# A change to a kernel

A Trainium2 kernel in raw Bass. Each change is traced through the code before it is run; then its result is given, and at the end why.

## The inputs

From the reference program:

~~~python
D_MODEL = 2048
BATCH = 1
SEQ = 128
DEPTH = 1
DEC_BATCH = 1
DEC_SEQ = 512
PAST_LEN = 128
GRID_W = 64
RET_HEADS = 8
RET_DK = 128
RET_DV = 128
D_RET = RET_HEADS * RET_DV
HG_HEADS = 8
HG_DK = 128
HG_DV = 128
D_HG = HG_HEADS * HG_DV
D_MIX = D_RET + D_HG
N_IN_PARTS = 9
D_IN = N_IN_PARTS * 1024
CHUNK = 64
ROPE_BASE = 10000.0
EPS = 1e-6
kernel_name = 'bidir_retention_hgrn2_hybrid_step'
F32 = jnp.float32
_drawn_inputs = setup_inputs
def setup_inputs(seed: int = 0) -> dict:
    key = jax.random.key(seed)
    ks = jax.random.split(key, 20)
    nrm = jax.random.normal
    state_ret_shape = (DEC_BATCH, DEPTH, RET_HEADS, RET_DK, RET_DV)
    state_hg_shape = (DEC_BATCH, DEPTH, HG_HEADS, HG_DK, HG_DV)
    base_decay = jnp.log(2.0 ** (-5.0 - jnp.arange(RET_HEADS, dtype=F32)))
    return {
        'x_prompt': nrm(ks[0], (BATCH, SEQ, D_MODEL), F32),
        'x_sample': nrm(ks[1], (DEC_BATCH, DEC_SEQ, D_MODEL), F32),
        'state_ret_fwd': nrm(ks[2], state_ret_shape, F32),
        'state_ret_bwd': nrm(ks[3], state_ret_shape, F32),
        'state_hgrn_fwd': nrm(ks[4], state_hg_shape, F32),
        'state_hgrn_bwd': nrm(ks[5], state_hg_shape, F32),
        'c': nrm(ks[6], (DEC_BATCH, D_MODEL), F32),
        'c_ctx': nrm(ks[7], (D_MODEL,), F32),
        'norm_w': 1.0 + 0.02 * nrm(ks[8], (DEPTH, D_MODEL), F32),
        'w_ada': 0.5 * D_MODEL ** -0.5 * nrm(ks[9], (DEPTH, D_MODEL, 3 * D_MODEL), F32),
        'b_ada': 0.02 * nrm(ks[10], (DEPTH, 3 * D_MODEL), F32),
        'w_in': D_MODEL ** -0.5 * nrm(ks[11], (DEPTH, D_MODEL, D_IN), F32),
        'ret_decay': base_decay[None, None, :] + 0.1 * nrm(ks[12], (DEPTH, 2, RET_HEADS), F32),
        'hg_lower_bounds': 0.1 * nrm(ks[13], (2, DEPTH + 1, D_HG), F32),
        'hg_norm_w': 1.0 + 0.02 * nrm(ks[14], (DEPTH, HG_DV), F32),
        'w_out': D_MIX ** -0.5 * nrm(ks[15], (DEPTH, D_MIX, D_MODEL), F32),
        'final_norm_w': 1.0 + 0.02 * nrm(ks[16], (D_MODEL,), F32),
    }
def setup_inputs(seed=0):
    import zlib
    import numpy as np
    out = dict(_drawn_inputs(seed))
    spreads = {}
    factors = {'state_hgrn_fwd': 5.947, 'state_hgrn_bwd': 6.983, 'hg_norm_w': 8.0, 'final_norm_w': 2.905}
    for name, (base, spread) in spreads.items():
        noise = np.random.default_rng([zlib.crc32(name.encode()), seed]).standard_normal(out[name].shape)
        drawn = base * np.exp(spread * noise) if base else spread * noise
        out[name] = __import__('jax').numpy.asarray(drawn.astype(out[name].dtype))
    for name, factor in factors.items():
        out[name] = (out[name] * factor).astype(out[name].dtype)
    return out
~~~

## The kernel

This version passes the check below. Parts that the changes do not touch are left out, as marked.

~~~python
from contextlib import ExitStack
import concourse.bass as bass
from concourse import mybir
P = 128
D_MODEL = 2048
KT = D_MODEL // P
CTX, LAT = 128, 512
T = CTX + LAT
TILES = T // P
HALF = T // 2
HEADS = 8
PARTS = 9
# ... lines 13 to 19 left out
CHUNKS = 2 * PARTS
# ... lines 21 to 26 left out
QUAD = P // 4
# ... lines 28 to 37 left out
SINGLE_CHUNKS = 2 * SINGLES
ADA_PIECES = SINGLES + (KT - SINGLES) // WK
X_SPANS = ((0, 4), (4, 8), (8, 12), (12, 14), (14, 16))
X_LOADS = len(X_SPANS)
# ... lines 42 to 50 stand in the diff
WARM = 12
PE_SQUARES = (1, 3, 5, 7, 9, 11, 15)
DVE_SQUARES = (0, 2, 4, 6, 8, 10, 12, 13, 14)
VECS = 6 * HEADS + P + 3 * KT
# ... lines 55 to 72 left out
C_ONES = P + 4
C_SEL = C_ONES + P
NSTART = C_SEL + QUAD
# ... lines 76 to 82 left out
def layer(nc, x_prompt, x_sample, s_ret_f, s_ret_b, s_hg_f, s_hg_b, c, c_ctx,
# ... lines 84 to 86 left out
    with ctx:
# ... lines 88 to 92 left out
            def at(self, h, k=None):
                return self.each * h + (self.each if k is None else k)
        def due(signal, h, k=None):
            value = signal.at(h, k)
            return not isinstance(value, int) or value > 0
# ... lines 98 to 108 left out
        gate_out = sb("gate_out", [P, GATE_HALF])
        hq_next = sb("hq_next", [P, T])
        ps = ctx.enter_context(nc.psum_tensor("ps", [P, 8, 512], F32))
        gate_dram = nc.dram_tensor("gate_scratch", (GATE_BLOCKS, 2 * 2, GATE_HALF), F32).ap()
# ... lines 113 to 115 left out
        ones, sel = con[:, C_ONES:C_ONES + P], con[:, C_SEL:C_SEL + QUAD]
# ... lines 117 to 157 left out
        S = cols(8 * P).rearrange("p (s t d) -> p s t d", s=2, t=4)
# ... lines 159 to 213 left out
        g_landed = [Signal(f"g_landed{j}", 16 * GATE_CHUNKS // GATE_SLOTS) for j in range(GATE_SLOTS)]
        g_step, g_sum, g_copied, g_io = Signal("g_step", GATE_STEPS), Signal("g_sum"), Signal("g_copied"), Signal("g_io", 2 * 16)
        h_norm, h_mod, h_hi, h_lo = Signal("h_norm"), Signal("h_mod"), Signal("h_hi"), Signal("h_lo")
        landed = [Signal(f"landed{j}", 16 * CHUNKS // 3) for j in range(3)]
        wt_hi, wt_lo, wt_used = Signal("wt_hi", CHUNKS), Signal("wt_lo", CHUNKS), Signal("wt_used", CHUNKS)
# ... lines 219 to 225 left out
        r_sT = Signal("r_sT", 2)
        r_sq, r_state, r_rms, r_scaled, r_gated = Signal("r_sq"), Signal("r_state"), Signal("r_rms", 2), Signal("r_scaled", 2), Signal("r_gated")
        r_high, r_low = Signal("r_high"), Signal("r_low")
# ... lines 229 to 238 left out
        h_kltok, h_state = Signal("h_kltok"), Signal("h_state")
        h_S = Signal("h_S", 3)
        xq, xa, xe = Signal("xq", LEVELS), Signal("xa", LEVELS), Signal("xe", LEVELS)
        lq, la = Signal("lq", LEVELS), Signal("la", PRODUCTS)
        h_sT = Signal("h_sT", PRODUCTS)
# ... lines 244 to 259 left out
        A, BB, C, DD = 4, 5, 6, 7
# ... lines 261 to 267 left out
        def ada_bank(piece):
            return C + piece % 2
# ... lines 270 to 282 left out
        def out_bank(nb, t):
            return ((0, 1, 2, 3, BB), (A, C, DD, 0, 1))[nb % 2][t]
        def ctx_scores(following, product):
            if following is None:
                return ps[:, BB if product <= 2 else DD, 0:P]
            return ps[:, DD, P:2 * P] if product < 4 else ps[:, DD, product % 2 * P:(product % 2 + 1) * P]
        def scores_bank(following, product):
            return C if following is not None and product in (5, 7) else A
# ... lines 291 to 298 left out
        def query_banks(h):
            return slice(A, C + 1, 2) if first_head(h) else slice(0, 2)
        ctx_tokens = kl_tokens[:, 0:WIDE]
        def ctx_columns(following):
            return ps[:, DD, 0:P] if following is not None else ps[:, DD, P:2 * P]
# ... lines 304 to 310 left out
        def gate_block(h):
            return h - GATE_FROM
# ... lines 313 to 318 left out
        def _(sp):
# ... lines 320 to 322 left out
                sp.dma_start(ada_raw[:, c % ADA_SLOTS, :], w_mod[c]).then_inc(a_landed[c % ADA_SLOTS].sem, 16)
            def load_gate(h, c):
                b, slot = gate_block(h), c % GATE_SLOTS
# ... lines 326 to 333 stand in the diff
                             ).then_inc(g_landed[slot].sem, 16)
            sp.dma_start(c_raw[:, 0, :], c_ctx.rearrange("(p k) -> p k", k=KT)).then_inc(c_in.sem, 16)
            sp.dma_start(c_raw[:, 1, :], c[0].rearrange("(p k) -> p k", k=KT)).then_inc(c_in.sem, 16)
# ... lines 337 to 340 left out
            def load(h, n):
                if n < 3:
                    if not (isinstance(h, int) and h == 0):
                        if due(wt_lo, h - 1, CHUNKS + n - 2):
                            sp.wait_ge(wt_lo.sem, wt_lo.at(h - 1, CHUNKS + n - 2))
                else:
                    if due(wt_lo, h, n - 2):
                        sp.wait_ge(wt_lo.sem, wt_lo.at(h, n - 2))
# ... lines 349 to 354 left out
            def items(n, h, prev):
# ... lines 356 to 359 left out
                if n == 6 and h is not None:
                    if prev is None:
                        sp.wait_ge(h_lo.sem, h_lo.at(KT - 1))
                    if due(pe_ro, h - 1):
# ... lines 364 to 366 left out
                if n == 8 and prev is not None:
                    sp.wait_ge(r_low.sem, r_low.at(prev))
                    sp.dma_start(o_hi_dram[bass.ds(prev, 1)].rearrange("h d t -> (h d) t"), o_one).then_inc(r_stored.sem, 16)
                    sp.dma_start(o_lo_dram[bass.ds(prev, 1)].rearrange("h d t -> (h d) t"), o_two).then_inc(r_stored.sem, 16)
                    store_states(prev, n_hg_f, n_hg_b, hst, h_state, h_state_stored)
# ... lines 372 to 379 left out
                if n == 17 and h is not None:
                    if due(pe_ho, h - 1):
# ... lines 382 to 384 left out
                    for s, old, at in ((0, s_hg_f, 0), (1, s_hg_b, 3)):
                        sp.dma_start(S[:, s, at, :], old[0, 0, bass.ds(h, 1)].rearrange("h d v -> (h d) v")).then_inc(h_S0.sem, 16)
                if n == 17 and prev is not None:
# ... lines 388 to 400 stand in the diff
                load_ada(c_)
                if c_ in chunks:
                    load(0, chunks[c_])
# ... lines 404 to 408 left out
            load(0, 9)
            sp.dma_start(con[:, C_RESET:NCONST], consts[:, C_RESET:NCONST]).then_inc(reset_in.sem, 16)
            load(0, 10)
# ... lines 412 to 421 stand in the diff
                if kt < HEADS:
                    sp.wait_ge(r_stored.sem, r_stored.at(last - 1))
                else:
# ... lines 425 to 427 left out
            def load_w_out(m):
                nb, j = min(m // WCHUNKS, OUT_BLOCKS - 1), m % WCHUNKS
                if m < 3:
                    sp.wait_ge(wt_lo.sem, wt_lo.at(last, CHUNKS - 2 + m))
# ... lines 432 to 448 left out
            store_states(last, n_hg_f, n_hg_b, hst, h_state, h_state_stored)
# ... lines 450 to 459 left out
            sp.wait_ge(g_io.sem, g_io.at(GATE_BLOCKS - 1))
# ... lines 461 to 496 left out
        def _(act):
# ... lines 498 to 500 left out
            for k in range(KT):
                j = [span[1] > k for span in X_SPANS].index(True)
                act.wait_ge(x_landed[j].sem, x_landed[j].at(0))
                if k >= SQUARES:
                    if k - SQUARES in PE_SQUARES:
                        act.wait_ge(x_total.sem, x_total.at(PE_SQUARES.index(k - SQUARES)))
                    else:
                        act.wait_ge(x_sum.sem, x_sum.at(max(DVE_SQUARES.index(k - SQUARES) - 1, 0)))
                act.activation(x_squares[:, k % SQUARES, :], x_in[:, k, :], ACT.Square).then_inc(x_sq.sem, 1)
            def split(h, n):
                act.wait_ge(landed[n % 3].sem, landed[n % 3].at(h, 16 * (n // 3 + 1)))
                if n >= 2:
                    if due(wt_used, h, n - 1):
                        act.wait_ge(wt_used.sem, wt_used.at(h, n - 1))
                elif not (isinstance(h, int) and h == 0):
                    if due(wt_used, h - 1, CHUNKS + n - 1):
                        act.wait_ge(wt_used.sem, wt_used.at(h - 1, CHUNKS + n - 1))
                act.activation(w_hi[:, n % 2, :], raw[:, n % 3, :], ACT.Copy).then_inc(wt_hi.sem, 1)
# ... lines 519 to 546 left out
            def group_columns(h):
                for s in range(2):
                    act.wait_ge(pe_group.sem, pe_group.at(h, s + 1))
                    if due(pe_hkl, h - 1):
# ... lines 551 to 553 left out
                if due(r_qdec, h - 1):
                    act.wait_ge(r_qdec.sem, r_qdec.at(h - 1))
                act.activation(rq[:, P:T], ps[:, GROUP_BANKS[2], :], ACT.Copy).then_inc(r_q.sem, 1)
                act.wait_ge(pe_group.sem, pe_group.at(h, 4))
                if due(pe_ru, h - 1):
                    act.wait_ge(pe_ru.sem, pe_ru.at(h - 1))
                act.activation(rk[:, P:T], ps[:, GROUP_BANKS[3], :], ACT.Copy, scale=DK_SCALE).then_inc(r_k.sem, 1)
            def context_group(h):
                act.wait_ge(wt_used.sem, wt_used.at(h, group_end(h)))
                if due(pe_hu, h - 1):
                    act.wait_ge(pe_hu.sem, pe_hu.at(h - 1))
                act.activation(ctx_tokens[:, 0:3 * P], ps[:, BB, 0:3 * P], ACT.Copy)
                act.activation(ctx_tokens[:, 3 * P:4 * P], ps[:, BB, 3 * P:4 * P], ACT.Copy, scale=DK_SCALE).then_inc(ctx_copied.sem, 1)
            def context_columns(h):
# ... lines 568 to 570 left out
                act.activation(rq[:, 0:P], ps[:, A, tile_cols(2)], ACT.Copy)
                act.activation(rk[:, 0:P], ps[:, A, tile_cols(3)], ACT.Copy).then_inc(ctx_copied.sem, 1)
            def queries(h):
                act.wait_ge(wt_used.sem, wt_used.at(h, query_chunk(h) + QUERY_CHUNKS))
                act.activation(halves(hq_next[:, :]), ps[:, query_banks(h), 0:HALF], ACT.Copy).then_inc(h_q.sem, 1)
            def tokens_first(h):
                act.wait_ge(pe_tok.sem, pe_tok.at(h, 1))
                if due(h_gated, h - 1):
                    act.wait_ge(h_gated.sem, h_gated.at(h - 1))
                act.activation(tok[:, 1:3, :], ps[:, 0:2, :], ACT.Copy).then_inc(tok_act.sem, 1)
            def tokens_context(h):
                act.wait_ge(wt_used.sem, wt_used.at(h))
                act.activation(tok[:, 0, :], ps[:, BB, :], ACT.Copy).then_inc(tok_act.sem, 1)
            def retention_gate(h):
                act.wait_ge(tok_act.sem, tok_act.at(h))
                act.wait_ge(tok_dve.sem, tok_dve.at(h))
                if due(h_stored, h - 1):
# ... lines 588 to 591 left out
            def retention_states(h):
                act.wait_ge(pe_ru.sem, pe_ru.at(h))
                if due(r_state_stored, h - 1):
                    act.wait_ge(r_state_stored.sem, r_state_stored.at(h - 1))
                act.activation(rst[:, 0, :], ps[:, C, 3 * P:4 * P], ACT.Copy)
                act.activation(rst[:, 1, :], ps[:, DD, 3 * P:4 * P], ACT.Copy).then_inc(r_state.sem, 1)
            def retention_norm(h, latent, context):
# ... lines 599 to 608 left out
                for t in range(TILES):
                    o = ps[:, latent, tile_cols(t - 1)] if t else ps[:, context, 0:P]
                    i = act.activation(sT[:, tile_cols(t)], o, ACT.Copy, scale=rms_r[:, t:t + 1])
# ... lines 612 to 614 left out
            def keys(h):
                act.wait_ge(pe_hkl.sem, pe_hkl.at(h))
                act.activation(kltok[:, 0:4, :], tiles(ps[:, C, :]), ACT.Copy)
                act.activation(kltok[:, 4:8, :], tiles(ps[:, DD, :]), ACT.Copy).then_inc(h_kltok.sem, 1)
            def context_states(h):
                act.wait_ge(pe_hu.sem, pe_hu.at(h))
                if due(h_state_stored, h - 1):
                    act.wait_ge(h_state_stored.sem, h_state_stored.at(h - 1))
                act.activation(hst[:, 0, :], ps[:, C, 0:P], ACT.Copy)
                act.activation(hst[:, 1, :], ps[:, DD, 0:P], ACT.Copy).then_inc(h_state.sem, 1)
# ... lines 625 to 629 left out
            def hgrn_norm(h):
                act.wait_ge(pe_ho.sem, pe_ho.at(h))
                for t in range(TILES):
                    o = ps[:, C, tile_cols(t - 1)] if t else ps[:, DD, 0:P]
# ... lines 634 to 639 left out
            def retention_high(h, out, context):
                act.wait_ge(pe_rt.sem, pe_rt.at(h))
                act.activation(out[:, P:T], ps[:, C, :], ACT.Copy)
                act.wait_ge(h_sT.sem, h_sT.at(h, 2))
                return act.activation(out[:, 0:P], context, ACT.Copy)
            def hgrn_high(h, out, context):
                act.wait_ge(pe_ht.sem, pe_ht.at(h))
                act.activation(out[:, P:T], ps[:, A, :], ACT.Copy)
                return act.activation(out[:, 0:P], context, ACT.Copy)
# ... lines 649 to 652 left out
                act.wait_ge(h_klx.sem, h_klx.at(h))
                act.activation(KL, KL, ACT.Exp).then_inc(h_ekl.sem, 1)
            def gate_rows(h):
                b = gate_block(h)
                act.wait_ge(g_sum.sem, g_sum.at(b))
                act.wait_ge(g_io.sem, g_io.at(b, 16))
                act.activation(gate_out[:, :], ps[:, DD, 2 * P:4 * P], ACT.Copy).then_inc(g_copied.sem, 1)
                act.wait_ge(g_copied.sem, g_copied.at(b))
                act.dma_start(gate_dram[bass.ds(b, 1)].rearrange("b q n -> (b q) n"), gate_out[0:P:QUAD, :]).then_inc(g_io.sem, 16)
            def items(n, h, prev):
                if prev is not None:
                    if n == 0:
                        tokens_context(prev)
# ... lines 666 to 695 left out
                if n == 11:
                    act.wait_ge(h_q.sem, h_q.at(h))
                    if due(lq, h - 1):
                        act.wait_ge(lq.sem, lq.at(h - 1))
                        act.wait_ge(pe_level.sem, pe_level.at(h - 1))
                    act.activation(hq, hq_next[:, :], ACT.Copy).then_inc(h_query.sem, 1)
                if n == 13:
# ... lines 703 to 706 left out
                    if due(r_qdec, h - 1):
                        act.wait_ge(r_qdec.sem, r_qdec.at(h - 1))
                    for s in range(2):
                        col = bass.ds(s * HEADS + h, 1)
                        act.activation(kcol[:, s:s + 1], kdec[:, col], ACT.Copy)
# ... lines 712 to 715 left out
                    if due(pe_ho, h - 1):
# ... lines 717 to 719 left out
                if n == 16:
                    act.wait_ge(r_dec.sem, r_dec.at(h))
                    act.wait_ge(pe_rkt.sem, pe_rkt.at(h))
                    for s in range(2):
                        act.activation(ktl[:, s, :, :], tiles(ps[:, A, s * P:(s + 3) * P]), ACT.Copy, scale=kcol[:, s:s + 1])
                    for s in range(2):
                        i = act.activation(kts[:, s, :], ctx_tokens[:, 3 * P:4 * P], ACT.Copy, scale=kcol[:, s:s + 1])
                    i.then_inc(r_kt.sem, 1)
                    scan_factors(h)
# ... lines 729 to 735 stand in the diff
                    if n == 0:
                        if prev is not None:
# ... lines 738 to 751 stand in the diff
                if m >= FIRST_PASS:
                    act.wait_ge(d_tile.sem, d_tile.at(0, min(m - FIRST_PASS + 1, EARLY)))
                elif m >= 2:
# ... lines 755 to 757 left out
                act.activation(out_w(m, 0), tiles(raw[:, m % 3, :]), ACT.Copy).then_inc(d_hi.sem, 1)
# ... lines 759 to 767 left out
            retention_norm(last, C, DD)
# ... lines 769 to 796 left out
            def finish_left(t):
# ... lines 798 to 800 left out
                act.activation(x, x, ACT.Copy, scale=rstd_o[:, t:t + 1]).then_inc(y_left[1].sem, 1)
# ... lines 802 to 821 left out
        def _(dve):
# ... lines 823 to 883 left out
            def split(h, n):
                dve.wait_ge(wt_hi.sem, wt_hi.at(h, n + 1))
                v.tensor_tensor(w_lo[:, n % 2, :], raw[:, n % 3, :], w_hi[:, n % 2, :].bitcast(F32),
                                ALU.subtract).then_inc(wt_lo.sem, 1)
# ... lines 888 to 904 left out
            def modulation(piece):
# ... lines 906 to 909 left out
                columns = ps[:, ada_bank(piece), 0:2 * n * QUAD].rearrange("p (q m) -> p m q", m=QUAD)[:, 0:2, :]
# ... lines 911 to 1009 left out
            def retention_chain(h):
# ... lines 1011 to 1013 left out
                for i in range(3):
                    v.scalar_tensor_tensor(out=rS[:, 0, i + 1, :], in0=rS[:, 0, i, :], scalar=gdec[:, bass.ds(h, 1)],
                                           in1=ps[:, C, tile_cols(i)], op0=ALU.mult, op1=ALU.add)
                    v.scalar_tensor_tensor(out=rS[:, 1, 2 - i, :], in0=rS[:, 1, 3 - i, :], scalar=gdec[:, bass.ds(h + HEADS, 1)],
                                           in1=ps[:, DD, tile_cols(2 - i)], op0=ALU.mult, op1=ALU.add).then_inc(r_S.sem, 1)
# ... lines 1019 to 1039 left out
            def gate_step(h, c):
                b, slot = gate_block(h), c % GATE_SLOTS
                if c == 0:
                    dve.wait_ge(g_io.sem, g_io.at(b, 16))
                dve.wait_ge(g_landed[slot].sem, g_landed[slot].at(b, 16 * (c // GATE_SLOTS + 1)))
                for kk in range(GATE_K):
                    for w in range(2):
                        k = GATE_K * c + kk
                        if k:
                            dve.wait_ge(g_step.sem, g_step.at(b, 2 * k + w - 1))
                        v.scalar_tensor_tensor(out=gate_sums[:, w, :], in0=gate_raw[:, slot, kk * WIDE:(kk + 1) * WIDE],
                                               scalar=c_sig[:, w, k:k + 1], in1=gate_sums[:, w, :],
                                               op0=ALU.mult, op1=ALU.add).then_inc(g_step.sem, 1)
            def differences(h, level):
# ... lines 1054 to 1057 left out
                if due(pe_level, h, level):
# ... lines 1059 to 1063 left out
            def chunk_states(h):
                dve.wait_ge(h_state.sem, h_state.at(h))
                dve.wait_ge(h_S0.sem, h_S0.at(h))
                if due(pe_ho, h - 1):
                    dve.wait_ge(pe_ho.sem, pe_ho.at(h - 1))
                for i in range(3):
                    v.scalar_tensor_tensor(out=S[:, 0, i + 1, :], in0=S[:, 0, i, :], scalar=dec[:, 0, i + 1:i + 2],
                                           in1=ps[:, C, tile_cols(i + 1)], op0=ALU.mult, op1=ALU.add)
                    v.scalar_tensor_tensor(out=S[:, 1, 2 - i, :], in0=S[:, 1, 3 - i, :], scalar=dec[:, 1, 4 - i:5 - i],
                                           in1=ps[:, DD, tile_cols(3 - i)], op0=ALU.mult, op1=ALU.add).then_inc(h_S.sem, 1)
                    dve.wait_ge(h_S.sem, h_S.at(h, i + 1))
            def place(h, following, product):
                scored, placed = pe_level.at(h, (product if following is None else product | 1) + 1), h_sT.at(h, product)
                if not isinstance(h, int):
                    scored, placed = dve.to_reg(scored), dve.to_reg(placed)
                if product:
                    dve.wait_ge(masks_in.sem, masks_in.at(0))
                dve.wait_ge(pe_level.sem, scored)
                out, scores = tiles(hsT[:, P:T]), tiles(ps[:, scores_bank(following, product), :])
                if product == 0:
                    if due(pe_ht, h - 1):
# ... lines 1085 to 1088 left out
                    v.tensor_copy(hsT[:, 0:P], ctx_scores(following, product)).then_inc(h_sT.sem, 1)
                else:
                    dve.wait_ge(h_sT.sem, placed)
                    i = v.copy_predicated(out, mask(product - 1).unsqueeze(1).broadcast_to([P, TILES - 1, P]), scores)
                    if product == 2 and following is not None:
                        i.then_inc(h_sT.sem, 1)
                    v.copy_predicated(hsT[:, 0:P], mask(product - 1), ctx_scores(following, product)).then_inc(h_sT.sem, 1)
            def hgrn_gated(h):
                dve.wait_ge(h_rms.sem, h_rms.at(h, 2))
                dve.wait_ge(h_silu.sem, h_silu.at(h))
                for t in range(TILES):
                    o = ps[:, C, tile_cols(t - 1)] if t else ps[:, DD, 0:P]
# ... lines 1101 to 1103 left out
            def items(n, h, prev):
                if prev is not None:
# ... lines 1106 to 1132 left out
                    if n == 5:
                        dve.wait_ge(r_high.sem, r_high.at(prev))
                        retention_low(o_one_r, o_two_r, ctx_columns(h)).then_inc(r_low.sem, 1)
# ... lines 1136 to 1149 left out
                if n == 12:
# ... lines 1151 to 1155 left out
                    if due(la, h - 1):
# ... lines 1157 to 1162 left out
                    if due(pe_rt, h - 1):
# ... lines 1164 to 1178 left out
                if n == 14:
                    dve.wait_ge(h_log.sem, h_log.at(h, 1))
                    if due(xa, h - 1):
# ... lines 1182 to 1185 left out
                if n == 16:
                    dve.wait_ge(strip_i.sem, strip_i.at(h))
                    dve.wait_ge(pe_rs.sem, pe_rs.at(h))
                    v.tensor_tensor(tiles(sT[:, P:T]), tiles(ps[:, C, :]), strip.unsqueeze(1).broadcast_to([P, TILES - 1, P]),
                                    ALU.mult).then_inc(r_sT.sem, 1)
# ... lines 1191 to 1193 left out
                if n == 16:
# ... lines 1195 to 1199 left out
                    v.tensor_tensor(sT[:, 0:P], ps[:, DD, 0:P], strip, ALU.mult).then_inc(r_sT.sem, 1)
                if n == 17:
                    differences(h, 0)
# ... lines 1203 to 1209 stand in the diff
                    if n == 0:
                        if prev is not None:
# ... lines 1212 to 1225 stand in the diff
                v.tensor_tensor(out_w(m, 1), tiles(raw[:, m % 3, :]), out_w(m, 0).bitcast(F32), ALU.subtract).then_inc(d_lo.sem, 1)
            split_w(0)
            items(CHUNKS - 1, last, None)
# ... lines 1229 to 1271 left out
            def gate_part(m):
# ... lines 1273 to 1279 left out
                if m >= 2:
                    if due(d_ev, 0, m - 1):
# ... lines 1282 to 1349 left out
        def _(pool):
# ... lines 1351 to 1354 left out
            def differences(h, level):
# ... lines 1356 to 1361 left out
                if due(pe_level, h, level):
# ... lines 1363 to 1374 left out
            def key_sum(h):
                pool.wait_ge(h_gate.sem, h_gate.at(h))
                if due(pe_level, h - 1):
                    pool.wait_ge(pe_level.sem, pe_level.at(h - 1))
                g.tensor_tensor(XE[:, 1, 1, :], K[:, 0, :], K[:, 1, :], ALU.add).then_inc(la.sem, 1)
            def items(n, h, prev):
# ... lines 1381 to 1395 left out
                if n == 15:
                    pool.wait_ge(r_dec.sem, r_dec.at(h))
                    pool.wait_ge(roped.sem, roped.at(h))
                    if due(pe_ro, h - 1):
# ... lines 1400 to 1409 left out
            def head(h, prev):
                for n in range(CHUNKS):
                    items(n, h, prev)
            head(0, None)
            head(1, 0)
            with pool.Fori(2, HEADS) as h:
                head(h, h - 1)
# ... lines 1417 to 1433 left out
        def _(pe):
            mm = nc.tensor.matmul
            pe.wait_ge(cs_ready.sem, cs_ready.at(0))
            def ada_chunk(c):
# ... lines 1438 to 1444 left out
                for kk in range(rows):
                    k = first + kk
                    for j in range(per):
                        g, at = (per * kk + j) % 4, (per * kk + j) * ADA_TILE
                        i = mm(ps[g * QUAD:(g + 1) * QUAD, bank, 0:ADA_TILE], cs[:, k, :], ada_raw[:, slot, at:at + ADA_TILE],
                               start=per * k < 4, stop=per * (KT - 1 - k) < 4)
                i.then_inc(a_used.sem, 1)
            def query_slice(h, n, half, kk):
                k, w, banks = half * KC + kk, slice(kk * P, (kk + 1) * P), query_banks(h)
                for step, (wt, x) in enumerate(((w_hi, hT_hi), (w_hi, hT_lo), (w_lo, hT_hi))):
                    for s in range(2):
                        ins = mm(ps[:, (banks.start, banks.stop - 1)[s], 0:HALF], wt[:, n % 2, w], x[:, k, s * HALF:(s + 1) * HALF],
# ... lines 1457 to 1459 left out
            def first_queries(half, slices):
                n = WCHUNKS - 1 if half == 0 else WCHUNKS + 1
                pe.wait_ge(wt_lo.sem, wt_lo.at(0, n + 1))
# ... lines 1463 to 1466 left out
            def modulation_columns(piece):
                pe.wait_ge(row_out.sem, row_out.at(piece))
                if piece < SINGLES:
                    mm(ps[:, ada_bank(piece), 0:P // 2], mod_row, ident[:, 0:P // 2], start=True, stop=False)
                    mm(ps[:, ada_bank(piece), 0:P // 2], mod_row, ident[:, P // 2:P], start=False, stop=True).then_inc(row_tr.sem, 1)
                else:
                    nc.tensor.transpose(ps[:, ada_bank(piece), 0:P], mod_row, ident).then_inc(row_tr.sem, 1)
            def group_part(n, kk, i, k):
                bank, w = GROUP_BANKS[i], slice(kk * WIDE + i * P, kk * WIDE + (i + 1) * P)
                mm(ps[:, bank, :], w_hi[:, n % 2, w], hT_hi[:, k, P:T], start=k == 0, stop=False)
                mm(ps[:, bank, :], w_hi[:, n % 2, w], hT_lo[:, k, P:T], start=False, stop=False)
                return mm(ps[:, bank, :], w_lo[:, n % 2, w], hT_hi[:, k, P:T], start=False, stop=k == KT - 1)
            def group_context(n, kk, k):
                w = slice(kk * WIDE, (kk + 1) * WIDE)
                mm(ps[:, BB, :], hT_hi[:, k, 0:P], w_hi[:, n % 2, w], start=k == 0, stop=False)
                mm(ps[:, BB, :], hT_hi[:, k, 0:P], w_lo[:, n % 2, w], start=False, stop=False)
                return mm(ps[:, BB, :], hT_lo[:, k, 0:P], w_hi[:, n % 2, w], start=False, stop=k == KT - 1)
            def first_group(e, kk, places=range(len(GROUP_PARTS) + 1)):
                k, n = WK * e + kk, first_chunk(e)
                if kk == 0 and places[0] == 0:
                    pe.wait_ge(wt_lo.sem, wt_lo.at(0, n + 1))
# ... lines 1488 to 1499 left out
            def idle(count):
                for _ in range(count):
                    mm(ps[:, 0, 0:P], ones, ones, start=True, stop=True)
            idle(WARM)
            for j in range(len(PE_SQUARES) + 1):
# ... lines 1505 to 1510 left out
                mm(ps[:, A, :], ones, squares[:, P:T], start=j == 0, stop=j == len(PE_SQUARES))
                mm(ps[:, BB, 0:P], ones, squares[:, 0:P], start=j == 0, stop=j == len(PE_SQUARES)).then_inc(x_total.sem, 1)
# ... lines 1513 to 1564 left out
            first_queries(0, range(4, KC))
            first_group(WCHUNKS - 1, 0)
            first_group(WCHUNKS - 1, 1)
            first_queries(1, range(KC))
# ... lines 1569 to 1575 stand in the diff
                           gate_sums[:, w, half * GATE_HALF:(half + 1) * GATE_HALF], start=True, stop=True)
                i.then_inc(g_sum.sem, 1)
            def chunk(h, n):
                half = n % 2
                pe.wait_ge(wt_lo.sem, wt_lo.at(h, n + 1))
                if half == 0:
# ... lines 1582 to 1584 left out
            def group_chunk(h, n):
                j = n - QUERY_CHUNKS
                pe.wait_ge(wt_lo.sem, wt_lo.at(h, n + 1))
# ... lines 1588 to 1601 left out
            def context_transposes(h):
# ... lines 1603 to 1605 left out
                if due(h_sT, h - 1, 7):
# ... lines 1607 to 1610 left out
            def token_chunk(h, n):
                j = n - COLUMN_CHUNKS
                pe.wait_ge(wt_lo.sem, wt_lo.at(h, n + 1))
                for at, t in enumerate((3, 4, 0, 1, 2) if j == 0 else (1, 2, 3, 4, 0)):
# ... lines 1615 to 1623 left out
                    for kk in range(WK):
                        k = WK * j + kk
                        w = slice(kk * WIDE, (kk + 1) * WIDE)
                        mm(out, hT_hi[:, k, tile_cols(t)], w_hi[:, n % 2, w], start=k == 0, stop=False)
                        mm(out, hT_hi[:, k, tile_cols(t)], w_lo[:, n % 2, w], start=False, stop=False)
                        i = mm(out, hT_lo[:, k, tile_cols(t)], w_hi[:, n % 2, w], start=False, stop=k == KT - 1)
# ... lines 1630 to 1633 left out
            def tile_scores(level, out, keys, queries):
                for c_ in range(4):
                    if level == 0:
                        partners = slice(P // 2, P) if c_ < 2 else slice(0, P // 2)
                    else:
                        partner = c_ ^ 1 if level == 1 else c_
                        partners = slice(partner * QUAD, (partner + 1) * QUAD)
                    rows = slice(c_ * QUAD, (c_ + 1) * QUAD)
                    i = mm(out[rows, partners], keys[:, rows], queries[:, partners], start=True, stop=True)
                return i
            def retention_updates(h):
# ... lines 1645 to 1647 left out
                pe.wait_ge(r_sT.sem, r_sT.at(h))
                for s, bank in ((0, C), (1, DD)):
                    for i in range(3):
                        mm(ps[:, bank, tile_cols(i)], ktl[:, s, i, :], rtok[:, 1 + s + i, :], start=True, stop=True)
                    ins = mm(ps[:, bank, 3 * P:4 * P], kts[:, s, :], rtok[:, 0, :], start=True, stop=True)
                ins.then_inc(pe_ru.sem, 1)
            def retention_outputs(h, latent, context):
# ... lines 1655 to 1657 left out
                for t in range(1, TILES):
                    out, at = ps[:, latent, tile_cols(t - 1)], tile_cols(t - 1)
                    mm(out, sT[:, tile_cols(t)], rtok[:, t, :], start=True, stop=False)
                    mm(out, rqd[:, 0, at], rS[:, 0, t - 1, :], start=False, stop=False)
                    mm(out, rqd[:, 1, at], rS[:, 1, t - 1, :], start=False, stop=True)
                mm(ps[:, context, 0:P], sT[:, 0:P], rtok[:, 0, :], start=True, stop=True).then_inc(pe_ro.sem, 1)
            def retention_columns(h, following):
                pe.wait_ge(r_gated.sem, r_gated.at(h))
                pe.wait_ge(h_S.sem, h_S.at(h))
                pe.wait_ge(h_state.sem, h_state.at(h))
                for t in range(1, TILES):
                    nc.tensor.transpose(ps[:, C, tile_cols(t - 1)], sT[:, tile_cols(t)], ident)
                nc.tensor.transpose(ctx_columns(following), sT[:, 0:P], ident).then_inc(pe_rt.sem, 1)
            def key_tokens(h):
# ... lines 1672 to 1674 left out
                for i, t in enumerate((0, 1, 2, 3)):
                    nc.tensor.transpose(ps[:, C, tile_cols(i)], KL[:, 0, tile_cols(t)], ident)
                for i, t in enumerate((0, 2, 3, 4)):
                    ins = nc.tensor.transpose(ps[:, DD, tile_cols(i)], KL[:, 1, tile_cols(t)], ident)
                ins.then_inc(pe_hkl.sem, 1)
            def chunk_updates(h):
                pe.wait_ge(h_kltok.sem, h_kltok.at(h))
                for i, t in enumerate((0, 1, 2, 3)):
                    mm(ps[:, C, tile_cols(i)], kltok[:, i, :], htok[:, t, :], start=True, stop=True)
                for i, t in enumerate((0, 2, 3, 4)):
                    ins = mm(ps[:, DD, tile_cols(i)], kltok[:, 4 + i, :], htok[:, t, :], start=True, stop=True)
                ins.then_inc(pe_hu.sem, 1)
            def level_scores(h, following, product):
                level = product - 1
                pe.wait_ge(la.sem, la.at(h, product + 1))
                if product:
                    pe.wait_ge(lq.sem, lq.at(h, product))
                    q, keys = XE[:, level % 2, 0, :], XE[:, level % 2, 1, :]
                    if following is None or product in (2, 4, 6):
                        pe.wait_ge(h_sT.sem, h_sT.at(h, product))
# ... lines 1695 to 1699 left out
                form = level if product else LEVELS
                for t in range(1, TILES):
                    tile_scores(form, ps[:, scores_bank(following, product), tile_cols(t - 1)], keys[:, tile_cols(t)], q[:, tile_cols(t)])
                if following is not None:
                    if product == 2:
                        pe.wait_ge(r_low.sem, r_low.at(h))
                elif following is None:
                    if product == 0:
                        pe.wait_ge(tok_act.sem, tok_act.at(h))
                    if product == 3:
                        pe.wait_ge(h_S.sem, h_S.at(h))
                        pe.wait_ge(h_state.sem, h_state.at(h))
                    if product == 4:
                        pe.wait_ge(o_lo.sem, o_lo.at(0))
                tile_scores(form, ctx_scores(following, product), keys[:, 0:P], q[:, 0:P]).then_inc(pe_level.sem, 1)
            def hgrn_outputs(h):
                pe.wait_ge(h_sT.sem, h_sT.at(h))
                pe.wait_ge(h_S.sem, h_S.at(h))
                pe.wait_ge(h_qr.sem, h_qr.at(h))
                for t in range(1, TILES):
                    out = ps[:, C, tile_cols(t - 1)]
                    mm(out, hsT[:, tile_cols(t)], htok[:, t, :], start=True, stop=False)
                    mm(out, F[:, 0, tile_cols(t)], S[:, 0, t - 1, :], start=False, stop=False)
                    mm(out, F[:, 1, tile_cols(t)], S[:, 1, t - 1, :], start=False, stop=True)
                mm(ps[:, DD, 0:P], hsT[:, 0:P], htok[:, 0, :], start=True, stop=True).then_inc(pe_ho.sem, 1)
# ... lines 1725 to 1729 left out
            def stage(n, h, prev):
                if n == 11 and prev is None:
                    context_transposes(h)
                if prev is not None:
# ... lines 1734 to 1738 left out
                    if n == 2:
                        chunk_updates(prev)
                    if n == 3:
# ... lines 1742 to 1747 stand in the diff
                    if n == 11:
                        context_transposes(h)
                        hgrn_outputs(prev)
                    if n == 13:
                        pe.wait_ge(ctx_copied.sem, ctx_copied.at(h))
                        hgrn_columns(prev, h)
                if n == 15:
# ... lines 1755 to 1758 left out
                    for t in range(1, TILES):
                        i = mm(ps[:, C, tile_cols(t - 1)], rk[:, tile_cols(t)], rq[:, tile_cols(t)], start=True, stop=True)
                    i.then_inc(pe_rs.sem, 1)
                    if due(h_low, h - 1):
                        pe.wait_ge(h_low.sem, h_low.at(h - 1))
# ... lines 1764 to 1771 stand in the diff
                        (group_chunk if grouped(h, n) else chunk if n < COLUMN_CHUNKS else token_chunk)(h, n)
                    stage(n, h, prev)
            head(0, None)
            head(1, 0)
            for h in range(2, HEADS):
                head(h, h - 1)
            last = HEADS - 1
            def out_tile(nb, m, kk, t, first=0, final=KT - 1):
                k, w = m % WCHUNKS * WK + kk, slice(kk * WIDE // P, (kk + 1) * WIDE // P)
                out, hi, lo = tiles(ps[:, out_bank(nb, t), :]), out_w(m, 0)[:, w, :], out_w(m, 1)[:, w, :]
                mm(out, hT_hi[:, k, tile_cols(t)], hi, start=k == first, stop=False)
                mm(out, hT_hi[:, k, tile_cols(t)], lo, start=False, stop=False)
                return mm(out, hT_lo[:, k, tile_cols(t)], hi, start=False, stop=k == final)
# ... lines 1785 to 1804 left out
            retention_outputs(last, C, DD)
# ... lines 1806 to 1837 left out
            def bank_read(nb, t):
                if nb == 1 and t == 3 or nb == 3 and t == 3:
                    if due(d_ev, nb - 1, 1):
                        pe.wait_ge(d_ev.sem, d_ev.at(nb - 1, 1))
                if nb == 1 and t == 4 or nb == 3 and t == 4:
                    if due(d_ev, nb - 1, 2):
                        pe.wait_ge(d_ev.sem, d_ev.at(nb - 1, 2))
                if nb == 2 and t < 2:
                    if due(d_ev, nb - 1, t + 1):
                        pe.wait_ge(d_ev.sem, d_ev.at(nb - 1, t + 1))
                if nb == 3 and t == 0:
                    if due(d_ev, nb - 2):
# ... lines 1850 to 1901 left out
def _constants():
# ... lines 1903 to 1907 left out
    con[:, C_SEL:C_SEL + QUAD] = p[:, None] % QUAD == np.arange(QUAD)[None, :]
# ... lines 1909 to 1921 left out
    both = slice(C_MASK + P, C_MASK + 2 * P)
# ... lines 1923 to 1926 left out
def _laid_out(inputs):
# ... lines 1928 to 1942 left out
    bias = np.zeros((GATE_BLOCKS, P, WIDE), np.float32)
# ... lines 1944 to 1978 left out
~~~

## The check

Each version is built for the chip and then run in the instruction-level simulator with its race detector on. The run must end, and the outputs must be finite and agree with the reference within bounds. A version can fail by a data race, a semaphore race, a deadlock, NaN or inf, wrong values, a read of memory that it has not written, or a refusal by the build. The simulator fills memory that was never written with NaN and refuses most reads of bytes that still belong to an earlier tile. The race detector takes semaphore waits and drains, with what follows from them, as order. Queue order serves between TensorE's matmuls and transposes, except in the row-tile case below; on another engine it does not order a compute instruction's write after an earlier compute instruction's read, whatever the distance. It also counts as data races, when nothing orders them, two engines on one PSUM bank and 32-partition quadrant, reads included; two matmuls from different row tiles of one tiling mode into one bank and quadrant; and two Pool instructions in which different Q7 cores both read or both write the same 16 partitions, the cores being counted from each operand's start partition. A wait on an engine's compute instruction covers its earlier compute instructions. Most reads of SBUF or PSUM bytes last written under another tensor's name are refused, padding included.

## Change 1, to the kernel above

~~~diff
--- before.py
+++ after.py
@@ -42,9 +42,9 @@
 SQUARES = 4
 GATE_BLOCKS, GATE_SLOTS = 4, 2
 GATE_FROM = 2
-GATE_PLACES = (2, 3, 5, 7, 9, 12, 14, 15)
-GATE_LOADS = (3, 4, 6, 8, 9, 11, 13, 16)
-GATE_CHUNKS = len(GATE_PLACES)
+GATE_BEGIN, GATE_END = (12, 13, 14, 15), (2, 3, 5, 7)
+BEGIN_LOADS, END_LOADS = (11, 12, 15, 16), (3, 4, 6, 8)
+GATE_CHUNKS = len(GATE_BEGIN) + len(GATE_END)
 GATE_K = KT // GATE_CHUNKS
 GATE_STEPS = 2 * KT
 GATE_HALF = WIDE // 2
@@ -326,8 +326,10 @@
                 if c >= GATE_SLOTS:
                     sp.wait_ge(g_step.sem, g_step.at(b, gate_done(c - GATE_SLOTS)))
                 else:
-                    sp.wait_ge(wt_lo.sem, wt_lo.at(h, 1))
-                if c == 0:
+                    sp.wait_ge(wt_lo.sem, wt_lo.at(h, 9))
+                if c == 1:
+                    if due(g_sum, b - 1):
+                        sp.wait_ge(g_sum.sem, g_sum.at(b - 1))
                     sp.dma_start(gate_sums[:, :, :], gate_bias[bass.ds(b, 1)].rearrange("b p n -> (b p) n").unsqueeze(1).broadcast_to([P, 2, WIDE])
                                  ).then_inc(g_io.sem, 16)
                 sp.dma_start(gate_raw[:, slot, :], w_gate[bass.ds(b * GATE_CHUNKS + c, 1)].rearrange("c p n -> (c p) n")
@@ -388,13 +390,15 @@
                     sp.wait_ge(h_low.sem, h_low.at(prev))
                     sp.dma_start(o_hi_dram[bass.ds(prev + HEADS, 1)].rearrange("h d t -> (h d) t"), o_one).then_inc(h_stored.sem, 16)
                     sp.dma_start(o_lo_dram[bass.ds(prev + HEADS, 1)].rearrange("h d t -> (h d) t"), o_two).then_inc(h_stored.sem, 16)
-            def head(h, prev, gating=False):
+            def head(h, prev, begins=False, ends=False):
                 for n in range(CHUNKS):
                     if not first_head(h) or n >= 12:
                         load(h, n)
                     items(n, h, prev)
-                    if gating and n in GATE_LOADS:
-                        load_gate(h, GATE_LOADS.index(n))
+                    if ends and n in END_LOADS:
+                        load_gate(h - 1, len(GATE_BEGIN) + END_LOADS.index(n))
+                    if begins and n in BEGIN_LOADS:
+                        load_gate(h, BEGIN_LOADS.index(n))
             load(0, 0)
             chunks = {5: 1, 10: 2, 14: 3, 18: 4, 22: 5, 26: 6, 29: 7}
             for c_ in range(ADA_CHUNKS):
@@ -412,10 +416,11 @@
             load(0, 11)
             head(0, None)
             head(1, 0)
-            with sp.Fori(GATE_FROM, GATE_FROM + GATE_BLOCKS) as h:
-                head(h, h - 1, True)
-            with sp.Fori(GATE_FROM + GATE_BLOCKS, HEADS) as h:
-                head(h, h - 1)
+            head(GATE_FROM, GATE_FROM - 1, begins=True)
+            with sp.Fori(GATE_FROM + 1, GATE_FROM + GATE_BLOCKS) as h:
+                head(h, h - 1, begins=True, ends=True)
+            head(GATE_FROM + GATE_BLOCKS, GATE_FROM + GATE_BLOCKS - 1, ends=True)
+            head(HEADS - 1, HEADS - 2)
             last = HEADS - 1
             def load_o(kt):
                 sp.wait_ge(wt_used.sem, wt_used.at(last, COLUMN_CHUNKS + kt // WK + 1))
@@ -729,7 +734,7 @@
                 if n == 17:
                     key_exponentials(h)
                     tokens_first(h)
-            def head(h, prev, gating=False):
+            def head(h, prev, ends=False):
                 for n in range(CHUNKS):
                     if not first_head(h) or n > WCHUNKS:
                         split(h, n)
@@ -738,14 +743,14 @@
                             items(CHUNKS - 1, prev, None)
                     else:
                         items(n - 1, h, prev)
-                if gating:
-                    gate_rows(h)
+                    if ends and n == 11:
+                        gate_rows(h - 1)
             head(0, None)
             head(1, 0)
-            with act.Fori(GATE_FROM, GATE_FROM + GATE_BLOCKS) as h:
-                head(h, h - 1, True)
-            with act.Fori(GATE_FROM + GATE_BLOCKS, HEADS) as h:
-                head(h, h - 1)
+            head(GATE_FROM, GATE_FROM - 1)
+            with act.Fori(GATE_FROM + 1, GATE_FROM + GATE_BLOCKS + 1) as h:
+                head(h, h - 1, ends=True)
+            head(HEADS - 1, HEADS - 2)
             last = HEADS - 1
             def split_w(m):
                 act.wait_ge(d_landed[m % 3].sem, d_landed[m % 3].at(m // 3))
@@ -1203,7 +1208,7 @@
                     boundary_decays(h)
                     query_factors(h)
                     tokens_last(h)
-            def head(h, prev, gating=False):
+            def head(h, prev, begins=False, ends=False):
                 for n in range(CHUNKS):
                     if not first_head(h) or n > WCHUNKS:
                         split(h, n)
@@ -1212,14 +1217,17 @@
                             items(CHUNKS - 1, prev, None)
                     else:
                         items(n - 1, h, prev)
-                        if gating and n - 1 in GATE_PLACES:
-                            gate_step(h, GATE_PLACES.index(n - 1))
+                        if ends and n - 1 in GATE_END:
+                            gate_step(h - 1, len(GATE_BEGIN) + GATE_END.index(n - 1))
+                        if begins and n - 1 in GATE_BEGIN:
+                            gate_step(h, GATE_BEGIN.index(n - 1))
             head(0, None)
             head(1, 0)
-            with dve.Fori(GATE_FROM, GATE_FROM + GATE_BLOCKS) as h:
-                head(h, h - 1, True)
-            with dve.Fori(GATE_FROM + GATE_BLOCKS, HEADS) as h:
-                head(h, h - 1)
+            head(GATE_FROM, GATE_FROM - 1, begins=True)
+            with dve.Fori(GATE_FROM + 1, GATE_FROM + GATE_BLOCKS) as h:
+                head(h, h - 1, begins=True, ends=True)
+            head(GATE_FROM + GATE_BLOCKS, GATE_FROM + GATE_BLOCKS - 1, ends=True)
+            head(HEADS - 1, HEADS - 2)
             last = HEADS - 1
             def split_w(m):
                 dve.wait_ge(d_hi.sem, d_hi.at(0, m + 1))
@@ -1569,7 +1577,8 @@
             def gate_reduced(h):
                 b = gate_block(h)
                 pe.wait_ge(g_step.sem, g_step.at(b))
-                pe.wait_ge(r_sT.sem, r_sT.at(h))
+                pe.wait_ge(h_S.sem, h_S.at(h))
+                pe.wait_ge(h_state.sem, h_state.at(h))
                 for q in range(4):
                     w, half = q // 2, q % 2
                     i = mm(ps[q * QUAD:(q + 1) * QUAD, DD, 2 * P:4 * P], ones[:, 0:QUAD],
@@ -1742,6 +1751,8 @@
                         retention_columns(prev, h)
                         level_scores(prev, h, 0)
                         level_scores(prev, h, 1)
+                    if n == 9 and 0 <= gate_block(prev) < GATE_BLOCKS:
+                        gate_reduced(prev)
                     if n in (5, 7, 9):
                         level_scores(prev, h, n - 3)
                         level_scores(prev, h, n - 2)
@@ -1764,8 +1775,6 @@
                     for t in range(1, TILES):
                         nc.tensor.transpose(ps[:, A, tile_cols(t - 1)], rk[:, tile_cols(t)], ident)
                     mm(ps[:, DD, 0:P], rk[:, 0:P], rq[:, 0:P], start=True, stop=True).then_inc(pe_rkt.sem, 1)
-                if n == 16 and 0 <= gate_block(h) < GATE_BLOCKS:
-                    gate_reduced(h)
             def head(h, prev):
                 for n in range(WCHUNKS if first_head(h) else 0, CHUNKS):
                     if not first_head(h) or n >= COLUMN_CHUNKS:
~~~

### Trace

1. Hunks in order.
 - Constants: 8 gate places become `GATE_BEGIN` (items 12 to 15 of head h) and `GATE_END` (items 2, 3, 5, 7 of head h+1), with matching load places.
 - SP `load_gate`: c<2 waits `wt_lo.at(h, 9)`; the bias DMA into `gate_sums` moves to c==1, behind `g_sum.at(b - 1)`.
 - SP `head` and its loops: heads 2, 3..5, 6 and 7.
 - ACT: `gate_rows(h - 1)` moves to n == 11 of the next head (reads bank DD columns 2P:4P; `g_sum`, `g_io`, `g_copied`).
 - DVE: `gate_step` is spread over two heads (`gate_raw`, `gate_sums`, `g_step`).
 - PE `gate_reduced`: waits `h_S` and `h_state` instead of `r_sT`; it is called as `gate_reduced(prev)` in stage 9, no longer in stage 16.

2. Counts. `GATE_CHUNKS` = 4 + 4 = 8, so `GATE_K` = 2, `g_landed` steps by 64 per block and `g_step` by 32, all as before. Blocks 0..3 begin in heads 2..5 and end in heads 3..6. SP and DVE begin in 2 and 3..5 and end in 3..5 and 6; ACT ends in its loop over 3..6; the PE test `0 <= gate_block(prev) < 4` holds for prev = 2..5. All four agree.

3. Can a load overwrite a `gate_raw` slot still being read? Block b, c=0 fills slot 0, last read by step 6 of b-1 at DVE item 5 (n=6). `wt_lo.at(h, 9)` comes from `split(h, 8)`, issued later on DVE, so it covers that read. c=1 fills slot 1, last read by step 7 at item 7, which follows `split(h, 8)`; that wait alone would not cover it. But c=1 first waits `g_sum.at(b - 1)`, and `gate_reduced` waits `g_step.at(b)` in full for that block. Closed. For b=0, `due` returns False on the integer 0, and nothing earlier uses the slots. Chunks c≥2 wait for `gate_done(c - 2)`, whose definition is left out but unchanged.

4. Is `gate_sums` safe under the new bias DMA? PE reads it in `gate_reduced`, whose last matmul increments `g_sum`; SP waits for that count before overwriting. DVE step 0 waits `g_io.at(b, 16)` = 32b+16, which needs store b-1 and bias b both complete. For b=1 that is 16+16+16 = 48, and no further increment can arrive before that step. The bias increment may precede ACT's wait on `g_io.at(b-1, 16)`, but bias b-1 has already met that threshold on every schedule. No ambiguous count.

5. Does the new chain close a cycle? In head 3, SP issues c=4 at n=3, c=5 at 4, c=6 at 6, c=7 at 8; DVE consumes them after items 2, 3, 5, 7, in loop trips n = 3, 4, 6, 8. PE stage 9 then gets `g_step`, ACT n=11 gets `g_sum`, and SP n=12 gets `g_sum`. DVE step 0 of block 1 runs at n=13. SP's c=2 at n=15 needs step 0, and c=3 at n=16 needs step 1 at n=14. Each waiter is later than its source, so the printed waits form no cycle.

6. Is `gate_reduced(prev)` safe against older contents of DD? `chunk_updates(prev)` filled all four tiles of DD; DVE's `chunk_states` and ACT's `context_states` read them. The added `h_S` and `h_state` waits cover those reads. DD columns 0:2P hold the context scores of products 4 and 5 from stage 7, which DVE `place` reads. The wait `h_sT.at(h, 6)` comes only in `level_scores(prev, h, 6)`, after `gate_reduced`. Whether `g_step` covers that `place` depends on its DVE item, left out. Open, not needed below.

7. What does PE do right after `gate_reduced`? In the same stage, `if n in (5, 7, 9)` runs `level_scores(prev, h, 6)` and `(prev, h, 7)`. With a following head, `ctx_scores` gives `ps[:, DD, product % 2 * P:...]`: DD 0:P, then P:2P, in all four quadrants, since `rows` runs over the four values of `c_`. Meanwhile ACT, released by `g_sum`, reads `ps[:, DD, 2 * P:4 * P]` on all 128 partitions. The columns are disjoint, but bank and quadrants match, and the Trainium skill's PSUM page says that a TensorE write with a ScalarE read on one bank and quadrant collides even at disjoint columns.

8. Does anything hold PE until ACT's copy is done? The printed waits of products 6 and 7 are `la`, `lq` and `h_sT.at(h, 6)`; none names `g_copied`, whose only printed wait is ACT's own. Could `la` or `lq` depend on ACT work after `gate_rows`? After n=11, ACT does `split(h, 12)` and item 11, and item 11 waits `pe_level.at(h - 1)`, the complete count including product 7. A dependence through any later ACT item would therefore be a cycle. Split 12 feeds chunk 12, after stage 9. So no ordering runs from the copy to these writes through the printed lines. Lines 1695 to 1699 are left out.

9. The other direction: is the copy ordered after the score writes? `gate_rows` waits `g_sum`, incremented before them. `split(h, 11)` waits `wt_used.at(h, 10)`, released by chunk 9, which PE runs before `stage(9, ...)`. The explicit `pe_level.at(h - 1)` wait is in item 11, after `gate_rows`; items up to 10 are partly left out, but an earlier complete wait would leave that one without purpose. On the printed lines the accesses are concurrent.

10. The same copy meets other users of DD. DVE `place` of products 6 and 7 reads DD 0:2P after `pe_level`, with no tie to `g_copied`; ACT and DVE reads of one bank and quadrant also count. In stage 11, `hgrn_outputs(prev)` writes DD 0:P behind `h_sT`, `h_S` and `h_qr`, none printed as following the gate copy. The old placement had the reduction at stage 16, away from these products.

11. Weighing. Buffers, semaphore totals and loop ranges hold. The unordered pair is ACT's `gate_out` copy from DD against PE's product 6 and 7 context scores in DD, first in head 3, with DVE's reads behind it. The detector judges order, so timing luck does not matter. A PSUM bank race is the forecast; only an unseen wait on `g_copied` would change that.

Verdict before the run: it fails with a data race (chance of passing: 9 in 100).

### Result

The version failed with a data race.

~~~text
PsumBankConflict: PSUM bank conflict (core 0): PE WRITE(ps) and the earlier DVE READ(ps) both use PSUM bank 7, partitions 0-31, and nothing orders them: the earlier instruction is DVE instruction #525 and engine PE is only synchronized with DVE instructions through #517.
Prior Instruction I-3446 : DVE CopyPredicated out=[dt.float32@area_set+21632:[[24832, 128], [1, 128]]] in=[dt.int32@con_set+1956:[[2980, 128], [1, 128]], dt.float32@ps_set+3712:[[4096, 128], [1, 128]]]  update:S[h_sT]++1
Current Instruction I-8381 :  PE Matmult wait:S[h_state]>=3 out=[dt.float32@ps_set+3840:[[4096, 32], [1, 256]]] in=[dt.float32@gate_sums_set:[[1024, 128], [1, 256]], dt.float32@con_set+132:[[2980, 128], [1, 32]]] start_tensor_calc=True stop_tensor_calc=True tile_size=(128, 32) tile_position=(0, 0) 
~~~

## Trying a fix

Step 6 left this pair open. The current PE Matmult writes `ps_set+3840`, which is 7 * 512 + 256: DD from column 2P, so `gate_reduced(2)` (`h_state` at least 3). The prior DVE #525 reads `ps_set+3712`, DD P:2P, into `hsT[:, 0:P]`: likely `place` of product 5. PE is ordered only through DVE #517, probably `split(h, 9)`. Moving the reduction to stage 9 put it ahead of the `h_sT.at(h, 6)` wait in `level_scores`. The reduction needs that wait itself. Steps 7 to 10 add the other half: the copy in `gate_rows` must finish before products 6 and 7 write DD. A PE wait on `g_copied` orders them, `place` and `hgrn_outputs` behind it; `gate_rows` is also taken one trip earlier.

~~~diff
--- before.py
+++ after.py
@@ -744,5 +744,5 @@
                     else:
                         items(n - 1, h, prev)
-                    if ends and n == 11:
+                    if ends and n == 10:
                         gate_rows(h - 1)
             head(0, None)
@@ -1578,4 +1578,5 @@
                 b = gate_block(h)
                 pe.wait_ge(g_step.sem, g_step.at(b))
+                pe.wait_ge(h_sT.sem, h_sT.at(h, 6))
                 pe.wait_ge(h_S.sem, h_S.at(h))
                 pe.wait_ge(h_state.sem, h_state.at(h))
@@ -1585,4 +1586,5 @@
                            gate_sums[:, w, half * GATE_HALF:(half + 1) * GATE_HALF], start=True, stop=True)
                 i.then_inc(g_sum.sem, 1)
+                pe.wait_ge(g_copied.sem, g_copied.at(b))
             def chunk(h, n):
                 half = n % 2
~~~

`h_sT` orders the earlier score reads before the reduction, and `g_copied` orders the copy before every later use of DD. No count changes. The new risk is a deadlock: PE now stops in stage 9 until ACT ends item 9 of the same head. The `split(h, 10)` before it needs only chunk 8, and `g_sum` comes before PE stops. An unprinted ACT item up to 9 that waits on later PE work would close a cycle; that seems unlikely. Chance of passing: 82 in 100.

The patched version passed the check.

The pass bears out the missing `h_sT` order, but not which product the read belonged to, which the try guessed. The copy race was never reported, so the `g_copied` wait and the move to `n == 10` are not proven singly; "seems unlikely" rested on left-out ACT items. The patch cures the shared use of DD. It gives up any overlap of PE's later stage 9 work with the copy. It was not run on a chip.

## Why change 1 failed

The deciding rule, in the check's text and on the Trainium skill's PSUM page, is per bank and quadrant, whatever the columns. Before the change the reduction ran in stage 16, behind `r_sT`, after `hgrn_outputs` had waited in stage 11 for the full `h_sT` count of the previous head. By that page an overlap on a chip raises a collision error and can corrupt the read.

The trace in hindsight. The forecast of a data race held, but by another pair than the one reported: steps 7 to 9 chose ACT's copy against PE's later scores. Step 6 had the right pair, DVE `place` in DD 0:2P against `gate_reduced`, and dropped it: "Open, not needed below" is false, since that pair stopped the run. The result settles its doubt: `g_step` does not cover the read. Step 11's "only an unseen wait on `g_copied` would change that" is false: the DVE read races before any copy.

Steps 8 and 9 rest on left-out lines, and "would leave that one without purpose" is a guess. That second race was not run to a report, since the first stopped the run; the printed lines leave it likely. The patched version does not have it: PE waits for `g_copied` before products 6 and 7.

To carry over. When a matmul into a shared PSUM bank moves to another pipeline stage, list each other engine's reads and writes that may still be pending on that bank and quadrant, whatever the columns, and find what orders each of them before the new write, directly or through a chain of waits. A doubt left open on such a read should weigh in the forecast.
